# A change to a kernel

A Trainium2 kernel in Tile. Each change is traced through the code before it is run; then its result is given, and at the end why.

## The inputs

From the reference program:

~~~python
D_MODEL = 1024
BATCH = 1
SEQ = 1024
DEPTH = 1
CTX_LEN = 256
GRID_W = 64
N_MOD = 6
EPS = 1e-6
GLA_HEADS = 4
GLA_DK = 64
GLA_DV = 128
GLA_LR = 16
GLA_TAU = 16.0
GLA_CHUNK = 64
ML_HEADS = 4
ML_DH = 128
ML_CHUNK = 64
CONV_K = 3
N_GROUPS = 4
EXP_PER_GROUP = 8
N_EXPERTS = N_GROUPS * EXP_PER_GROUP
TOP_K = 2
D_EXPERT = 512
MOE_BLOCK = 128
GLA_QK_W = GLA_HEADS * GLA_DK
GLA_V_W = GLA_HEADS * GLA_DV
ML_W = ML_HEADS * ML_DH
MIX_W = GLA_V_W + ML_W
IN_SPLITS = (GLA_QK_W, GLA_QK_W, GLA_V_W, GLA_V_W, 2 * GLA_LR, 2 * ML_W, ML_W, ML_W, 2 * ML_HEADS, 2 * ML_HEADS)
IN_W = sum(IN_SPLITS)
MIX_WIDTH = 512
N_BRANCH = 4
MLA_HEADS = 8
QK_NOPE = 64
QK_ROPE = 32
V_HEAD = 64
Q_LORA = 384
KV_LORA = 256
ROPE_THETA = 10000.0
Q_BLOCK = 128
POOL_WINDOWS = (2, 4, 8, 16)
POOL_GROUP = MIX_WIDTH // 4
SSD_HEADS = 8
SSD_HEADDIM = 64
SSD_GROUPS = 2
SSD_STATE = 64
SSD_CHUNK = 128
CONV_WIDTH = 4
SSD_XBC = SSD_HEADS * SSD_HEADDIM + 2 * SSD_GROUPS * SSD_STATE
LRU_BLOCKS = 8
def setup_inputs(seed=0):
    out = dict(first_inputs(seed))
    for name, value in second_inputs(seed + 1).items():
        if name != "x":
            out[name + "_2"] = value
    return out
def setup_inputs(seed=0):
    import zlib
    import numpy as np
    out = dict(_drawn_inputs(seed))
    spreads = {}
    factors = {'ml_conv_b': 8.0,
     'ml_i_b': 8.0,
     'ml_norm_g': 3.014,
     'router_group_b': 3.49,
     'router_expert_b': 4.253,
     'q_norm_2': 8.0,
     'kv_norm_2': 8.0,
     'ssd_conv_b_2': 48.168,
     'ssd_d_2': 39.336,
     'lru_conv_b_2': 12.986,
     'lru_b_a_2': 200.0,
     'lru_b_i_2': 64.0,
     'g_ple_2': 200.0,
     'pool_scale_2': 5.961,
     'ssd_dt_bias_2': 64.0,
     'ssd_a_log_2': 8.0,
     'ssd_norm_2': 8.0,
     'lru_w_a_2': 2.925,
     'g_mlp_2': 3.628}
    for name, (base, spread) in spreads.items():
        noise = np.random.default_rng([zlib.crc32(name.encode()), seed]).standard_normal(out[name].shape)
        drawn = base * np.exp(spread * noise) if base else spread * noise
        out[name] = __import__('jax').numpy.asarray(drawn.astype(out[name].dtype))
    for name, factor in factors.items():
        out[name] = (out[name] * factor).astype(out[name].dtype)
    return out
~~~

## The kernel

This version passes the check below. Parts that the changes do not touch are left out, as marked.

~~~python
from contextlib import ExitStack
import numpy as np
import concourse.bass as bass
import concourse.tile as tile
from concourse import mybir
F32 = mybir.dt.float32
F32R = mybir.dt.float32r
BF16 = mybir.dt.bfloat16
I32 = mybir.dt.int32
AF = mybir.ActivationFunctionType
OP = mybir.AluOpType
AX = mybir.AxisListType
PSUM = bass.MemoryType.PSUM
EPS = 1e-6
NEG = -1e30
BLOCKS = ((128,) * 3 + (64,), (128,) * 2 + (64,), (128, 64)) + ((128,),) * 5 + ((64,),) * 10 + ((32,),) * 11 + ((64,), (32,), (32,))
# ... lines 17 to 23 stand in the diff
    v = np.asarray(v).reshape(-1)
    return v.reshape(-1, 128).T
def _ttile(w):
    k, m = w.shape
# ... lines 28 to 34 left out
def _layout(inp):
# ... lines 36 to 42 left out
    gq, gk, gv, gg, glr, mqk, mv, mo, mi, mf = np.split(
# ... lines 44 to 57 left out
    def put(name, a):
        CV[name] = (sum(c.shape[1] for c in cv), a.shape[1])
        cv.append(a)
# ... lines 61 to 84 left out
    cap = np.float32([sum(b) for b in BLOCKS] + [0] * 96)
    base = np.float32([128 * sum(len(b) for b in BLOCKS[:i]) for i in range(32)] + [0] * 96)
    number = p + 1e5 * np.maximum(p - (31 - FIXED), 0)
# ... lines 88 to 90 left out
    o["rtc"] = np.concatenate([np.stack([cap, base, 128 * NB - cap, p, number, 5000 + 2 * p], 1), token.reshape(128, 32),
                               np.tile(number[:32], (128, 1))], 1).astype(np.float32)
# ... lines 93 to 98 left out
    o["ew"] = np.concatenate([g["expert_w_in"][0], g["expert_w_out"][0]], 1).reshape(32, 12, 128, 1024)
# ... lines 100 to 102 left out
    c_q, c_kv, k_r, u_pool, z, xbc, dt, lru_g, lru_x, gates = np.split(G["w_in"], pts, axis=1)
# ... lines 104 to 110 left out
    for h in range(8):
        n, r = uq[:, h, :64], uq[:, h, 64:]
        rs = np.concatenate([r[:, 16:], r[:, :16]], 1)
        uqt.append(_ttile(np.concatenate([n, r, rs] if h % 2 == 0 else [r, rs, n], 1)))
# ... lines 115 to 120 left out
    for j, n in enumerate(("lru_w_a", "lru_w_i")):
# ... lines 122 to 135 left out
class Kern:
    def __init__(self, es, tc, I, O, taps):
# ... lines 138 to 140 left out
        self.dr = es.enter_context(tc.tile_pool(name="dram", bufs=1, space=bass.MemoryType.DRAM))
        self.n = 0
        self.consts()
    def pool(self, es, name, bufs, **k):
        return es.enter_context(self.tc.tile_pool(name=name, bufs=bufs, reuse_waits="tile", **k))
    def tap(self, name, src, view=None):
# ... lines 147 to 150 left out
        pool = es.enter_context(self.tc.tile_pool(name="ps", bufs=1, space=PSUM, reuse_waits="tile"))
# ... lines 152 to 154 left out
    def psum(self, tag="p", shape=(128, 512)):
        pool, n = self.bk[tag]
        return pool.tile(list(shape), F32, tag="b" + tag, name="p" + tag, bufs=n)
    def consts(self):
# ... lines 159 to 163 left out
        self.ident = cp.tile([128, 128], F32, name="ident")
        nc.vector.tensor_scalar(self.ident, it, 0.0, None, op0=OP.is_equal)
# ... lines 166 to 170 left out
        self.cle = cp.tile([128, 128], F32, name="cle")
        nc.vector.tensor_scalar(self.cle, it, 0.0, NEG, op0=OP.is_lt, op1=OP.mult)
# ... lines 173 to 185 left out
    def split(self, hi, lo, src, eng=None):
        self.nc.scalar.activation(hi, src, AF.Copy)
        (eng or self.nc.vector).tensor_tensor(lo, src, hi.bitcast(F32), op=OP.subtract)
# ... lines 189 to 197 left out
    def load_t(self, pl, src, kn=8, raw_bufs=2, bufs=2, tag="t"):
        raw = pl.tile([128, kn, 128], F32, tag=tag + "raw", name="traw", bufs=raw_bufs)
        self.nc.sync.dma_start(raw, src)
        hi = pl.tile([128, kn, 128], F32R, tag=tag + "hi", name="thi", bufs=bufs)
        lo = pl.tile([128, kn, 128], F32R, tag=tag + "lo", name="tlo", bufs=bufs)
        self.split(hi, lo, raw)
        return raw, hi, lo
    def proj_t(self, W, H, ntok, evac, kn=8, tag="d"):
        _, hi, lo = W
# ... lines 207 to 212 left out
    def load_n(self, pl, src, n=4, raw_bufs=3, bufs=6, rp=None, engs=()):
        out = []
        for i in range(n):
            raw = (rp or pl).tile([128, 2, 512], F32, tag="nraw", name="nraw", bufs=raw_bufs)
            self.nc.sync.dma_start(raw, src[i])
            hi = pl.tile([128, 2, 512], F32R, tag="nhi", name="nhi", bufs=bufs)
            lo = pl.tile([128, 2, 512], F32R, tag="nlo", name="nlo", bufs=bufs)
# ... lines 220 to 222 left out
    def tok_n(self, p, W, H, t, kn=8):
        s = slice(t * 128, t * 128 + 128)
        for k in range(kn):
            _, hi, lo = W[k // 2]
            self.mm3(p, (H[0][:, k, s], H[1][:, k, s]), (hi[:, k % 2], lo[:, k % 2]), k == 0, k == kn - 1)
    def bcast_load(self, dst, src, off, n):
        self.nc.sync.dma_start(dst, bass.AP(tensor=src.tensor, offset=src.offset + off, ap=[[0, dst.shape[0]], [1, n]]))
    def phase_a(self, keep):
# ... lines 231 to 245 left out
        with ExitStack() as es:
# ... lines 247 to 252 left out
            wp = self.pool(et, "wAT", 2)
            with ExitStack() as e2:
# ... lines 255 to 372 left out
                cs = tp.tile([128, 8, 256], F32, tag="ada", name="cs", bufs=5)
# ... lines 374 to 386 left out
            self.sm = kp.tile([72, 1280], F32, name="sm")
            sp = self.pool(et, "sAT", 2)
# ... lines 389 to 397 left out
            for j in range(8):
# ... lines 399 to 403 left out
                raw = sp.tile([128, 16, 64], F32, tag="craw", name="craw")
# ... lines 405 to 458 left out
            sp = self.pool(es, "sAN", 2)
            wp = self.pool(es, "wAN", 2)
# ... lines 461 to 463 left out
            for j in range(4):
                W = self.load_n(wp, I["wAN"][j], raw_bufs=1, bufs=5)
                if j < 2:
                    pcx = [self.psum() for _ in range(2)]
                    for k in range(8):
                        for t in range(2):
                            c = slice(t * 128, t * 128 + 128)
                            _, hi, lo = W[k // 2]
# ... lines 472 to 513 left out
        ps = self.psum()
# ... lines 515 to 539 left out
    def step(self, d, j):
# ... lines 541 to 581 left out
    def gla_prep(self, gp, p, d, qkf):
# ... lines 583 to 591 left out
        T = gp.tile([128, 8, 128], F32, tag=f"T{d}", name="T")
# ... lines 593 to 675 left out
        ps = self.psum()
# ... lines 677 to 701 left out
        ps = self.psum()
# ... lines 703 to 716 left out
        ps = self.psum()
# ... lines 718 to 766 left out
    def mlstm_out(self, pl, c, ip):
# ... lines 768 to 777 left out
        at = pl.tile([128, 4, 128], F32, tag="at", name="at", bufs=2)
# ... lines 779 to 781 left out
        for d in range(2):
            pu = self.psum("s")
# ... lines 784 to 787 left out
            D = pl.tile([128, 4, 128], F32, tag="D", name="D", bufs=2)
# ... lines 789 to 820 left out
        W = []
# ... lines 822 to 902 left out
    def first(self):
        nc, I = self.nc, self.I
        with ExitStack() as e1:
# ... lines 906 to 912 left out
                self.SM = self.pool(e1, "sm", 1).tile([128, 8, 8, 129], F32, name="SM", bufs=1)
# ... lines 914 to 937 left out
            with ExitStack() as e3:
# ... lines 939 to 941 left out
                wp = [self.pool(e3, f"wO{j}", 1, side="right") for j in range(3)]
# ... lines 943 to 960 left out
    def top2(self, pl, t):
# ... lines 962 to 964 left out
        def first(mx, at, vals):
# ... lines 966 to 972 left out
        V.scalar_tensor_tensor(g(e), o[:, :4, None].to_broadcast([128, 4, 8]), 1e30, g(self.L[:, t, 4:]), op0=OP.mult, op1=OP.add)
        first(m1, i1, e)
        V.tensor_scalar(o, fm, i1, None, op0=OP.is_equal)
        V.scalar_tensor_tensor(e, o, -3e30, e, op0=OP.mult, op1=OP.add)
        first(m2, i2, e)
        V.scalar_tensor_tensor(self.eM[:, t], fm, i2, o, op0=OP.is_equal, op1=OP.add)
        V.tensor_tensor(self.eC[:, t + 1], self.eC[:, t], self.eM[:, t], op=OP.add)
    def route(self, rp):
# ... lines 981 to 991 left out
        pc, pk, pr, pt = [self.psum() for _ in range(4)]
        nc.tensor.matmul(pc[:, :32], self.ones, C[:, 8], start=True, stop=True)
        nc.tensor.matmul(pc[:32, 32:33], C[:, 8], self.ones[:, :1], start=True, stop=True)
        be = lambda x: x[:, None, :].to_broadcast([128, 8, 32])
        oh = [T(128, 8, 32, tag=f"oh{j}") for j in range(2)]
        for j in range(2):
            V.tensor_tensor(oh[j], be(self.fm), self.top[:, 2 * j + 3, :, None].to_broadcast([128, 8, 32]), op=OP.is_equal)
# ... lines 999 to 1001 left out
        less, more, at, rc = T(32, 32), T(32, 32), T(32, 32), T(32, 1)
# ... lines 1003 to 1005 left out
        V.tensor_scalar(at, fo[:32, :32], rc, None, op0=OP.is_equal)
        nc.tensor.matmul(pk[:32, :32], self.ones[:32, :32], less, start=True, stop=True)
        nc.tensor.matmul(pk[:1, 32:64], part[:32], at, start=True, stop=True)
        rank = T(32, 32)
        V.tensor_scalar(rank, pk[:32, :32], part[:32], None, op0=OP.is_equal)
        self.ord = self.mk.tile([1, 32], I32, name="ord")
        V.tensor_copy(self.ord, pk[:1, 32:64])
        V.tensor_scalar(cnt, pc[:, :32], 127.0, None, op0=OP.add)
        for i, c in enumerate((capc, basec, novc)):
            tm = nc.tensor.matmul(pk[:, 64 + i * 32:96 + i * 32], c[:32].to_broadcast([32, 128]), rank, start=True, stop=True)
        pcap, pbase, pnov = [pk[:, 64 + i * 32:96 + i * 32] for i in range(3)]
        fl = lambda x: x.rearrange("p t e -> p (t e)")
        with self.tc.issue_after(tm.ins):
# ... lines 1019 to 1043 left out
        for j in range(2):
            E = P if j else V
            a, e, b = T(128, 8, 128, dt=BF16), T(128, 8, NT, dt=BF16, tag=f"oh{j}"), T(128, 8, 2, NT, dt=BF16)
            V.tensor_tensor(a, fo[:, None, :].to_broadcast([128, 8, 128]), row[:, :, j, None].to_broadcast([128, 8, 128]),
                            op=OP.is_equal)
            V.tensor_tensor(e, fo[:, None, :NT].to_broadcast([128, 8, NT]), blk[:, :, j, None].to_broadcast([128, 8, NT]),
                            op=OP.is_equal)
            E.tensor_tensor(b, e[:, :, None, :].to_broadcast([128, 8, 2, NT]),
                            tok[:, :, j, :, None].to_broadcast([128, 8, 2, NT]), op=OP.mult)
# ... lines 1053 to 1056 left out
        free = T(128, NT)
        V.tensor_scalar(free, pt[:, :NT], 0.0, big, op0=OP.is_equal, op1=OP.mult)
        V.scalar_tensor_tensor(free, pt[:, NT:2 * NT], 256.0, free, op0=OP.mult, op1=OP.add)
        V.scalar_tensor_tensor(self.tabf, pt[:, :NT], -1.0, free, op0=OP.add, op1=OP.add)
# ... lines 1061 to 1063 left out
        last = V.tensor_scalar(self.gidx, self.sidx, 1, None, op0=OP.arith_shift_right)
        with self.tc.issue_after(last.ins):
# ... lines 1066 to 1075 left out
            gm, _, m1, _, m2, _ = [self.top[:, i] for i in range(6)]
            ex, gs, e2, den = T(128, 8, 4), T(128, 8), T(128, 8), T(128, 8)
            V.tensor_tensor(ex, self.L[:, :, 0:4], gm[:, :, None].to_broadcast([128, 8, 4]), op=OP.subtract)
# ... lines 1079 to 1085 left out
            V.tensor_tensor(self.wt[:, :, 0], gs, den, op=OP.mult)
            V.tensor_tensor(self.wt[:, :, 1], self.wt[:, :, 0], e2, op=OP.mult)
        self.iof = fo[:, :NT]
    def gather(self, n, xg, g_idx, s_idx):
# ... lines 1090 to 1117 stand in the diff
            for i in range(4):
                k = q * 4 + i
# ... lines 1120 to 1143 stand in the diff
        self.scatter(128, y, s_idx)
    def block_packed(self, pl, W, xg, s_idx):
        nc = self.nc
        one = lambda shape, name, dt=F32R: pl.tile(shape, dt, tag=name, name=name, bufs=1)
        lo, hi = slice(0, 64), slice(64, 128)
        def packed(name, kn, src):
            pt = self.psum("y128")
            for i in range(kn):
                nc.tensor.transpose(pt[:, i * 64:i * 64 + 64], src[lo, i * 128:i * 128 + 128], self.ident[lo, lo])
            v = pt[:, :kn * 64].rearrange("p (i t) -> p i t", i=kn)
            x = one([128, kn, 128], name)
            self.split(x[:, :, lo], x[:, :, hi], v)
# ... lines 1156 to 1170 stand in the diff
        ga = one([128, 512], "ga", F32)[lo]
        for j in range(2):
# ... lines 1173 to 1180 stand in the diff
        for j in range(2):
            c = slice(j * 512, j * 512 + 512)
            whole(y[lo, c], p[j], y[lo, c])
        self.scatter(64, y, s_idx)
    def block_plain(self, pl, W, n, xg, s_idx, ps):
        nc = self.nc
# ... lines 1187 to 1192 stand in the diff
                k = q * 4 + i
                nc.tensor.transpose(pt[:, i * 128:i * 128 + n], xg[lo, k * 128:k * 128 + 128], self.ident[lo, lo])
            src = pt.rearrange("p (i t) -> p i t", i=4)[:, :, :n]
            if q:
# ... lines 1197 to 1224 stand in the diff
        self.scatter(n, y, s_idx)
    def block_small(self, pl, W, xg, s_idx, ps):
        nc = self.nc
        one = lambda shape, name: pl.tile(shape, F32, tag=name, name=name, bufs=1)
# ... lines 1229 to 1246 stand in the diff
            return o
        pg = self.psum("g" + ps)
        yield from products(pg, x, 0, 8)
        o, ga = halves(pg, "od"), one([128, 512], "ga")
# ... lines 1251 to 1262 stand in the diff
        for i in range(2):
            nc.vector.tensor_tensor(y[:, i * 512:i * 512 + 512], o[q[i]], py[q[i]], op=OP.add)
        self.scatter(n, y, s_idx)
# ... lines 1266 to 1278 stand in the diff
        return lambda c: self.I["ew"][bass.ds(v, 1), c].rearrange("o p f -> p (o f)")
# ... lines 1280 to 1287 stand in the diff
            xg = pl.tile([128, 1024], F32, name=f"xg{len(todo)}", bufs=1) if len(todo) < xgs else todo[len(todo) - xgs][1]
            if len(todo) < xgs:
                nc.gpsimd.memset(xg, 0.0)
            todo.append((n, xg, self.gidx[:n, b:b + 1], self.sidx[:n, b:b + 1]))
        for a in todo[:xgs]:
# ... lines 1293 to 1359 stand in the diff
                nc.gpsimd.memset(xg, 0.0)
                cnt = pl.tile([128, 1], F32, name="cnt")
                nc.vector.memset(cnt, float(NB))
                end = nc.values_load(self.nblk[0:1, 0:1], min_val=0, max_val=NT - NB)
                with tc.For_i(0, end, 1):
# ... lines 1365 to 1375 left out
                    si = pl.tile([128, 1], I32, tag="si", name="si", bufs=1)
                    nc.vector.tensor_copy(si, sv)
                    gi = pl.tile([128, 1], I32, tag="gi", name="gi", bufs=1)
                    nc.vector.tensor_scalar(gi, si, 1, None, op0=OP.arith_shift_right)
# ... lines 1380 to 1386 stand in the diff
        self.tap("wt", self.wt)
    def ple_up(self, pl):
        nc, I = self.nc, self.I
        self.pwd = self.dr.tile([1024, 1024], F32, name="pwd")
        def load(src):
            r = pl.tile([128, 2, 256], F32, tag="pr", name="pr", bufs=1)
            nc.sync.dma_start(r, src)
            return r
        for h in range(2):
            ph, pq = [pl.tile([128, 2, 512], F32R, tag=n, name=n, bufs=1) for n in ("ph", "pq")]
            for i in range(2):
                s = slice(i * 256, i * 256 + 256)
                t = h * 512 + i * 256
                self.split(ph[:, :, s], pq[:, :, s], load(I["pT"][:, :, t:t + 256].rearrange("k p t -> p k t")))
            for c in range(4):
                wh, wl = [pl.tile([128, 2, 256], F32R, tag=n, name=n, bufs=1) for n in ("wh", "wl")]
                s = slice(c % 2 * 256, c % 2 * 256 + 256)
                self.split(wh, wl, load(I["wple"][c // 2, 0, :, :, s]))
                for t in range(4):
# ... lines 1406 to 1413 left out
                    yield
    def to_T(self, src, t, H, gain, tag="p"):
        nc = self.nc
        s = slice(t * 128, t * 128 + 128)
        for q in range(2):
            pt = self.psum(tag)
            for i in range(4):
                k = q * 4 + i
                nc.tensor.transpose(pt[:, i * 128:i * 128 + 128], src[:, k * 128:k * 128 + 128], self.ident)
# ... lines 1423 to 1428 left out
    def rms(self, pl, src, scr, tag="rms"):
        nc = self.nc
        s1 = pl.tile([128, 1], F32, tag=tag, name="rms", bufs=3)
        nc.scalar.activation(scr, src, AF.Square, accum_out=s1)
        self.rsq(s1, s1, 1024)
        return s1
    def combine(self, p0, pl, H, tab):
        nc, I = self.nc, self.I
        self.x2d = self.dr.tile([1024, 1024], F32, name="x2d")
        self.zd = self.dr.tile([1024, 512], F32, name="zd")
        g2 = p0.tile([128, 1024], F32, name="g2", bufs=1)
        fg = p0.tile([128, 1024], F32, name="fg", bufs=1)
        first = []
        for t in range(8):
# ... lines 1443 to 1446 left out
            if t == 0:
                nc.sync.dma_start(x, self.x1d[rows])
                self.bcast_load(g2, self.md, 3 * 1024, 1024)
                self.bcast_load(fg, I["final_norm_g"], 0, 1024)
# ... lines 1451 to 1453 left out
            if t == 0:
                self.later = [ld.ins]
# ... lines 1456 to 1462 left out
            with ExitStack() as eo:
                for f in first:
                    eo.enter_context(self.tc.issue_after(f))
                E = nc.gpsimd if t > 1 else nc.vector
                for i, c in enumerate(parts):
# ... lines 1468 to 1480 left out
                pw = nc.gpsimd.tensor_tensor(r, r, self.nhalf[:, :2], op=OP.pow)
                b = pl.tile([128, 1024], F32, tag="cb", name="cb", bufs=2)
                ts = nc.vector.tensor_scalar(b, a, r[:, 1:2], None, op0=OP.mult)
            if t == 0:
                first = [ts.ins, pw.ins]
            self.to_T(b, t, H, "g_mix")
            if t == 2:
                self.later += [ts.ins, act.ins]
# ... lines 1489 to 1522 left out
    def mla_prep(self, H, tab):
# ... lines 1524 to 1526 left out
        with ExitStack() as es:
# ... lines 1528 to 1546 left out
            def latent(pl, j0, n, gain, name, d):
                hi = pl.tile([128, n, 1024], F32R, name=name + "h")
                lo = pl.tile([128, n, 1024], F32R, name=name + "l")
# ... lines 1550 to 1604 left out
        pl = self.pool(es, "att", 1)
# ... lines 1606 to 1671 left out
    def conv4(self, pl, raw, acc, w, i, bias):
        nc = self.nc
        nc.scalar.activation(acc, raw, AF.Identity, bias=bias, scale=self.col(w, i * 4 + 3))
        for k in (2, 1, 0):
            s = 3 - k
            nc.vector.scalar_tensor_tensor(acc[:, s:], raw[:, :1024 - s], self.col(w, i * 4 + k), acc[:, s:],
                                           op0=OP.mult, op1=OP.add)
    def pooling(self, H):
        nc, I = self.nc, self.I
        with ExitStack() as es:
            pl = self.pool(es, "pool", 1)
            wp = pl.tile([128, 4, 128], F32, name="wp")
            nc.sync.dma_start(wp, I["wpool"])
# ... lines 1685 to 1689 left out
            for g in range(4):
# ... lines 1691 to 1695 left out
                src = u
                for s in range(g + 1):
                    d = 1 << s
                    o = pl.tile([128, 1024], F32, tag=f"w{s % 2}", name="ws", bufs=2)
                    nc.vector.tensor_tensor(o[:, d:], src[:, d:], src[:, :1024 - d], op=OP.add)
                    nc.vector.tensor_copy(o[:, :d], src[:, :d])
                    src = o
                d_ = pl.tile([128, 1024], F32, tag="d", name="d", bufs=2)
                nc.vector.scalar_tensor_tensor(d_[:, w:], src[:, w:], 1.0 / w, u[:, w:], op0=OP.mult, op1=OP.subtract)
                nc.vector.tensor_tensor(d_[:, :w], src[:, :w], tf[:, :w], op=OP.mult)
                nc.vector.tensor_tensor(d_[:, :w], d_[:, :w], u[:, :w], op=OP.subtract)
                y = pl.tile([128, 1024], F32, tag="y", name="y", bufs=2)
                for h in range(2):
                    p = self.psum()
                    nc.tensor.matmul(p, wp[:, g], d_[:, h * 512:h * 512 + 512], start=True, stop=True)
                    nc.scalar.activation(y[:, h * 512:h * 512 + 512], p, AF.Copy, scale=self.col("pool_scale", g))
                nc.sync.dma_start(self.yd[1][:, g], y)
    def softplus(self, pl, out, z, tag, neg=False):
# ... lines 1714 to 1730 left out
    def lru(self, H):
        nc, I = self.nc, self.I
        with ExitStack() as es:
# ... lines 1734 to 1739 left out
            for j in range(4):
                raw = pl.tile([128, 1024], F32, tag="lraw", name="lraw", bufs=2)
                def ev(h, p):
                    nc.scalar.activation(raw[:, h * 512:h * 512 + 512], p, AF.Copy)
                self.proj_t(self.tile2(12 + j), H, 1024, ev)
                xc = pl.tile([128, 1024], F32, tag="lxc", name="lxc", bufs=2)
                self.conv4(pl, raw, xc, "lcw", j, self.col("lru_conv_b", j))
# ... lines 1747 to 1773 left out
    def ssd(self, H):
        nc, I = self.nc, self.I
        with ExitStack() as es:
# ... lines 1777 to 1780 left out
            for j in range(6):
                raw = pl.tile([128, 1024], F32, tag="sraw", name="sraw", bufs=2)
                def ev(h, p):
                    nc.scalar.activation(raw[:, h * 512:h * 512 + 512], p, AF.Copy)
                self.proj_t(self.tile2(6 + j), H, 1024, ev)
                self.conv4(pl, raw, xT[:, j], "scw", j, self.col("ssd_conv_b", j))
# ... lines 1787 to 1790 left out
            nc.vector.tensor_scalar(dt, dt, rv[:64, 2:3], None, op0=OP.add)
            R = pl.tile([64, 2, 128], F32, name="R")
            self.softplus(pl, R[:, 0], dt, "ssp")
            ah = pl.tile([64, 1], F32, name="ah")
# ... lines 1795 to 1800 stand in the diff
            nc.tensor.transpose(ps[:1, 128:192], R[:, 1, 127:128], self.ident[:64, :64])
            dtc = pl.tile([128, 64], F32, name="dtc")
            nac = pl.tile([128, 64], F32, name="nac")
            eac = pl.tile([128, 64], F32, name="eac")
            ar = pl.tile([1, 64], F32, name="ar")
            nc.vector.tensor_copy(dtc, ps[:, 0:64])
            nc.vector.tensor_scalar(nac, ps[:, 64:128], -1.0, None, op0=OP.mult)
# ... lines 1808 to 1812 left out
            nc.vector.tensor_tensor(dec, nac, pb[:, :64], op=OP.add)
# ... lines 1814 to 1820 left out
            self.bcast_load(db, I["ssd_d"], 0, 8)
# ... lines 1822 to 1825 left out
            for c in range(8):
# ... lines 1827 to 1830 left out
                for i in range(4):
                    nc.tensor.transpose(px[:, i * 128:i * 128 + 128], xT[:, i, s], self.ident)
                nc.tensor.transpose(pB[:, :128], xT[:, 4, s], self.ident)
# ... lines 1834 to 1836 left out
                nc.scalar.activation(bn, pB[:, :128], AF.Copy)
                col = lambda t: t[:, c:64:8, None].to_broadcast([128, 8, 64])
                xd = pl.tile([128, 512], F32, tag="xd", name="xd", bufs=2)
                xe = pl.tile([128, 512], F32, tag="xe", name="xe", bufs=2)
# ... lines 1841 to 1856 stand in the diff
                for g in range(2):
                    r = slice(g * 64, g * 64 + 64)
                    pc = self.psum()
                    nc.tensor.matmul(pc[:, :128], xT[r, 4, s], xT[r, 5, s], start=True, stop=True)
                    nc.vector.tensor_tensor(D[:, g * 4:g * 4 + 4], D[:, g * 4:g * 4 + 4],
                                            pc[:, None, :128].to_broadcast([128, 4, 128]), op=OP.mult)
                    if c:
                        p = self.psum()
                        nc.tensor.matmul(p[:, :256], xT[r, 5, s], S[r], start=True, stop=True)
                        yo.append(p)
                for h in range(8):
                    nc.tensor.matmul(py[:, h * 64:h * 64 + 64], D[:, h], xd[:, h * 64:h * 64 + 64], start=True, stop=True)
                y = pl.tile([128, 512], F32, tag="sy", name="sy", bufs=2)
                nc.vector.tensor_tensor(h8(y), h8(xn), db[:, :, None].to_broadcast([128, 8, 64]), op=OP.mult)
                nc.vector.tensor_tensor(y, y, py, op=OP.add)
                if c:
                    t = pl.tile([128, 512], F32, tag="st", name="st", bufs=1)
                    for g in range(2):
                        nc.vector.tensor_tensor(h8(t)[:, g * 4:g * 4 + 4], yo[g][:, :256].rearrange("p (h d) -> p h d", h=4),
                                                eac[:, g * 32 + c:g * 32 + c + 25:8, None].to_broadcast([128, 4, 64]), op=OP.mult)
                    nc.vector.tensor_tensor(y, y, t, op=OP.add)
                if c < 7:
# ... lines 1879 to 1885 left out
                    else:
                        nc.vector.tensor_tensor(Sn.rearrange("p (h d) -> p h d", h=4), S.rearrange("p (h d) -> p h d", h=4),
                                                dS[:, :, c:c + 1].to_broadcast([128, 4, 64]), op=OP.mult)
# ... lines 1889 to 1897 left out
                for i in range(4):
                    nc.tensor.transpose(pt[:, i * 128:i * 128 + 128], y[:, i * 128:i * 128 + 128], self.ident)
                nc.vector.tensor_tensor(yt, pt.rearrange("p (i t) -> p i t", i=4),
                                        self.col("ssd_norm", 0, 4)[:, :, None].to_broadcast([128, 4, 128]), op=OP.mult)
                nc.sync.dma_start(self.yd[2][:, :, s], yt)
    def gates(self, H, fill):
        nc = self.nc
        for n, b in enumerate((1, 3, 2, 0)):
            for j in range(8):
# ... lines 1907 to 1911 left out
                if n * 8 + j > 20:
                    for _ in range(2):
                        next(fill, None)
    def merge(self, M):
        nc, I = self.nc, self.I
        with ExitStack() as es:
            pls = [self.pool(es, f"merge{i}", 1) for i in range(2)]
            for n, b in enumerate((1, 3, 2, 0)):
# ... lines 1920 to 1922 left out
                for i in range(4):
                    yr = pls[0].tile([128, 1024], F32, tag="yr", name="yr", bufs=2)
                    nc.sync.dma_start(yr, self.yd[b][:, i])
                    self.split(yh[:, i], yl[:, i], yr)
                for j in range(8):
                    sg = []
                    for h in range(2):
                        sg.append(pls[0].tile([128, 512], F32, tag="sg", name="sg", bufs=3))
# ... lines 1931 to 1943 left out
        pl = self.pool(es, "out2", 1)
# ... lines 1945 to 1961 left out
    def ff(self, es, pools, H, X):
        nc, I = self.nc, self.I
        pl = self.pool(es, "ff", 1)
        pools.append(pl)
        for g in range(16):
# ... lines 1967 to 1969 left out
            for i in range(2):
                raw = pl.tile([128, 1024], F32, tag="fraw", name="fraw", bufs=2)
                nc.sync.dma_start(raw, I["ff2"][g, :, i])
                hi = pl.tile([128, 1024], F32R, tag="fhi", name="fhi", bufs=3)
                lo = pl.tile([128, 1024], F32R, tag="flo", name="flo", bufs=3)
# ... lines 1975 to 1996 left out
        W = [self.load_n(p, I["wpg"][j], raw_bufs=1, bufs=4, rp=p1) for j, p in enumerate((p1, p2))]
# ... lines 1998 to 2031 left out
    def second(self):
# ... lines 2033 to 2036 left out
        with ExitStack() as e1:
# ... lines 2038 to 2064 left out
            with ExitStack() as e2:
                wp = self.pool(e2, "wO2", 1, side="right")
# ... lines 2067 to 2109 left out
~~~

## The check

Each version is built for the chip and then run in the instruction-level simulator with its race detector on. The run must end, and the outputs must be finite and agree with the reference within bounds. A version can fail by a data race, a semaphore race, a deadlock, NaN or inf, wrong values, a read of memory that it has not written, or a refusal by the build. The simulator fills memory that was never written with NaN and refuses most reads of bytes that still belong to an earlier tile. Tile gives a tile its slot at its first write; tiles of one tag take their slots in the order in which the code first writes them, while other ready work may be reordered; a deadlock over slots is found when the kernel is built.

## Change 1, to the kernel above

~~~diff
--- before.py
+++ after.py
@@ -17,7 +17,10 @@
 FIXED = 3
 NB = sum(len(b) for b in BLOCKS)
 NT = 64
-MANY = (30, 29, 3, 4, 0, 5, 1, 6, 2, 7)
+MANY = (30, 29, 0, 1, 2, 3, 4, 5, 6, 7)
+FEW = (31,) + tuple(range(8, 29))
+PLACES = {"ew": 10, "ehi": 12, "elo": 12, "eraw": 4}
+TWELFTH, LANDING = 1.45, 1.5
 FIRST = (8, 10, 0, 12, 14, 4, -1, 1, 5, -2, 2, 6, 3, 7)
 DVQ = (2, 6)
 def _cols(v):
@@ -1090,28 +1093,17 @@
         self.nc.gpsimd.indirect_dma_start(out=xg[:n], out_offset=None, in_=self.h2d,
                                           in_offset=bass.IndirectOffsetOnAxis(ap=g_idx, axis=0),
                                           bounds_check=1023, oob_is_err=False)
-    def weights(self, pl, src):
-        have = {}
-        def W(c):
-            if c not in have:
-                raw = pl.tile([128, 1024], F32, tag="eraw", name="eraw", bufs=4)
-                self.nc.scalar.dma_start(raw, src(c))
-                hi = pl.tile([128, 1024], F32R, tag="ehi", name="ehi", bufs=12)
-                lo = pl.tile([128, 1024], F32R, tag="elo", name="elo", bufs=12)
-                self.split(hi, lo, raw)
-                have[c] = hi, lo
-            return have[c]
-        return W
     def early_weights(self, pl, src):
         W = []
         for c in range(12):
             tag = ("ehi", "elo")[c % 2]
-            W.append(pl.tile([128, 1024], F32, tag=tag, name=tag, bufs=12))
+            W.append(pl.tile([128, 1024], F32, tag=tag, name=tag, bufs=PLACES[tag]))
             self.nc.sync.dma_start(W[c], src(c))
-        return W.__getitem__
+        return W
     def block(self, pl, W, xg, s_idx):
         nc = self.nc
         one = lambda shape, name, dt=F32R: pl.tile(shape, dt, tag=name, name=name, bufs=1)
+        yield 0.9, 2.2, ()
         xh, xl = one([128, 8, 128], "xh"), one([128, 8, 128], "xl")
         for q in range(2):
             pt = self.psum("y128")
@@ -1120,24 +1112,23 @@
                 nc.tensor.transpose(pt[:, i * 128:i * 128 + 128], xg[:, k * 128:k * 128 + 128], self.ident)
             s = slice(q * 4, q * 4 + 4)
             self.split(xh[:, s], xl[:, s], pt.rearrange("p (i t) -> p i t", i=4))
-        yield
         pg, pu = self.psum("g128"), self.psum("g128")
         for k in range(8):
+            yield 1.37, 2.2 * (k == 7), (k,)
             self.pair((pg, pu), (xh[:, k], xl[:, k]), W(k), k == 0, k == 7)
-            yield
         ga = one([128, 512], "ga", F32)
         nc.scalar.activation(ga, pg, AF.Silu)
         nc.vector.tensor_tensor(ga, ga, pu, op=OP.mult)
+        yield 0.44, 1.6, ()
         pt = self.psum("y128")
         for i in range(4):
             nc.tensor.transpose(pt[:, i * 128:i * 128 + 128], ga[:, i * 128:i * 128 + 128], self.ident)
         ah, al = one([128, 4, 128], "ah"), one([128, 4, 128], "al")
         self.split(ah, al, pt.rearrange("p (i t) -> p i t", i=4))
-        yield
         py = [self.psum("y128") for _ in range(2)]
         for k in range(4):
+            yield 1.37, 0, (8 + k,)
             self.pair(py, (ah[:, k], al[:, k]), W(8 + k), k == 0, k == 3)
-            yield
         y = one([128, 1024], "ey", F32)
         nc.scalar.activation(y[:, :512], py[0], AF.Copy)
         nc.vector.tensor_copy(y[:, 512:], py[1])
@@ -1156,15 +1147,15 @@
             return x
         def products(p, x, k0, kn):
             for k in range(kn):
+                yield 0.92, 4.2 * (k0 + k == 7), (k0 + k,)
                 for i, w in enumerate(W(k0 + k)):
                     for j in range(2):
                         nc.tensor.matmul(p[j], x[:, k], w[:, j * 512:j * 512 + 512], start=k + i == 0, stop=k == kn - 1 and i == 1)
-                yield
         def whole(out, p, t):
             nc.scalar.activation(t, p[hi], AF.Copy)
             nc.vector.tensor_tensor(out, t, p[lo], op=OP.add)
+        yield 0.6, 1.6, ()
         x = packed("xh", 8, xg)
-        yield
         p = [self.psum("g128") for _ in range(2)]
         yield from products(p, x, 0, 8)
         g = one([64, 2, 512], "xl", F32)
@@ -1173,8 +1164,8 @@
             whole(g[:, j], p[j], g[:, j])
         nc.scalar.activation(ga, g[:, 0], AF.Silu)
         nc.vector.tensor_tensor(ga, ga, g[:, 1], op=OP.mult)
+        yield 0.3, 1.6, ()
         a = packed("ah", 4, ga)
-        yield
         p = [self.psum("y128") for _ in range(2)]
         yield from products(p, a, 8, 4)
         y = one([128, 1024], "ey", F32)
@@ -1187,6 +1178,7 @@
         one = lambda shape, name: pl.tile(shape, F32, tag=name, name=name, bufs=1)
         lo, hi = slice(0, n), slice(n % 128, n % 128 + n)
         x = one([128, 8, n], "xh")
+        yield 0.95, 1.5, ()
         for q in range(2):
             pt = self.psum("y" + ps)
             for i in range(4):
@@ -1197,28 +1189,27 @@
                 nc.vector.tensor_copy(x[:, 4:], src)
             else:
                 nc.scalar.activation(x[:, :4], src, AF.Copy)
-        yield
         pg, pu = self.psum("g" + ps), self.psum("g" + ps)
         for k in range(8):
+            yield 0.88, 2.0 * (k == 7), (k,)
             w = W(k)
             nc.tensor.matmul(pg[lo], x[:, k], w[:, :512], start=k == 0, stop=k == 7)
             nc.tensor.matmul(pu[hi], x[:, k], w[:, 512:], start=k == 0, stop=k == 7)
-            yield
         ga = one([128, 512], "ga")
         nc.scalar.activation(ga[hi], pg[lo], AF.Silu)
         nc.vector.tensor_tensor(ga[hi], ga[hi], pu[hi], op=OP.mult)
+        yield 0.44, 1.2, ()
         pt = self.psum("y" + ps)
         for i in range(4):
             nc.tensor.transpose(pt[:, i * 128:i * 128 + n], ga[hi, i * 128:i * 128 + 128], self.ident[hi, hi])
         a = one([128, 4, n], "ah")
         nc.vector.tensor_copy(a, pt.rearrange("p (i t) -> p i t", i=4)[:, :, :n])
-        yield
         py = [self.psum("y" + ps) for _ in range(2)]
         for k in range(4):
+            yield 0.88, 0, (8 + k,)
             w = W(8 + k)
             nc.tensor.matmul(py[0][lo], a[:, k], w[:, :512], start=k == 0, stop=k == 3)
             nc.tensor.matmul(py[1][hi], a[:, k], w[:, 512:], start=k == 0, stop=k == 3)
-            yield
         y = one([n, 1024], "ey")
         nc.scalar.activation(y[:, :512], py[0][lo], AF.Copy)
         nc.vector.tensor_copy(y[:, 512:], py[1][hi])
@@ -1229,18 +1220,18 @@
         q = [slice(i * 32, i * 32 + 32) for i in range(4)]
         n, m = 32, slice(0, 64)
         x = one([128, 8, n], "xh")
+        yield 0.45, 1.2, ()
         pt = self.psum("y" + ps)
         for k in range(8):
             nc.tensor.transpose(pt[:, k * n:k * n + n], xg[:n, k * 128:k * 128 + 128], self.ident[:n, :n])
         nc.scalar.activation(x, pt[:, :8 * n].rearrange("p (k t) -> p k t", k=8), AF.Copy)
-        yield 1
         def products(p, v, k0, kn):
             for k in range(0, kn, 2):
+                yield 0.88, 3.5 * (k0 + k == 6), (k0 + k, k0 + k + 1)
                 w = [W(k0 + k), W(k0 + k + 1)]
                 for j in range(4):
                     nc.tensor.matmul(p[q[j]], v[:, k + j // 2], w[j // 2][:, j % 2 * 512:j % 2 * 512 + 512], start=k == 0,
                                      stop=k == kn - 2)
-                yield 2
         def halves(p, tag):
             o = one([64, 512], tag)
             nc.scalar.activation(o, p[64:], AF.Copy)
@@ -1251,12 +1242,12 @@
         nc.vector.tensor_tensor(o, o, pg[m], op=OP.add)
         nc.scalar.activation(ga[q[1]], o[q[0]], AF.Silu)
         nc.vector.tensor_tensor(ga[q[1]], ga[q[1]], o[q[1]], op=OP.mult)
+        yield 0.25, 1.0, ()
         pt = self.psum("y" + ps)
         for i in range(4):
             nc.tensor.transpose(pt[:, i * n:i * n + n], ga[q[1], i * 128:i * 128 + 128], self.ident[q[1], q[1]])
         a = one([128, 4, n], "ah")
         nc.vector.tensor_copy(a, pt[:, :4 * n].rearrange("p (i t) -> p i t", i=4))
-        yield 1
         py = self.psum("g" + ps)
         yield from products(py, a, 8, 4)
         o, y = halves(py, "od"), one([n, 1024], "ey")
@@ -1266,13 +1257,6 @@
     def scatter(self, n, y, s_idx):
         self.nc.gpsimd.indirect_dma_start(out=self.y2d, out_offset=bass.IndirectOffsetOnAxis(ap=s_idx, axis=0),
                                           in_=y[:n], in_offset=None, bounds_check=2047, oob_is_err=False)
-    def plain_weights(self, pl, src, bufs, ahead=0):
-        def load(c):
-            w = pl.tile([128, 1024], F32, tag="ew", name="ew", bufs=bufs)
-            self.nc.sync.dma_start(w, src(c))
-            return w
-        have = [load(c) for c in range(ahead)]
-        return lambda c: have[c] if c < ahead else load(c)
     def expert(self, v):
         if isinstance(v, int):
             return lambda c: self.I["ew"][v, c]
@@ -1280,8 +1264,8 @@
     def place(self, i):
         if i >= 32 - FIXED:
             return i
-        return (self.nc.scalar if i < 8 else self.nc.sync).value_load(self.ord[0:1, i:i + 1], min_val=0, max_val=31)
-    def blocks(self, pl, xgs, order, load, ps, pace):
+        return self.nc.sync.value_load(self.ord[0:1, i:i + 1], min_val=0, max_val=31)
+    def blocks(self, pl, xgs, order, W, ps):
         nc, todo = self.nc, []
         for i, j in order:
             b, n = sum(len(r) for r in BLOCKS[:i]) + j, BLOCKS[i][j]
@@ -1293,67 +1277,104 @@
             self.gather(*a)
         for u, (i, j) in enumerate(order):
             n, xg, _, s_idx = todo[u]
-            if j == 0:
-                W = load(i)
+            w = lambda c, i=i: W[i, c]
             if n == 32:
-                steps = self.block_small(pl, W, xg, s_idx, ps)
+                steps = self.block_small(pl, w, xg, s_idx, ps)
             elif i < 8:
-                steps = self.block(pl, W, xg, s_idx) if n == 128 else self.block_packed(pl, W, xg, s_idx)
+                steps = self.block(pl, w, xg, s_idx) if n == 128 else self.block_packed(pl, w, xg, s_idx)
             else:
-                steps = self.block_plain(pl, W, n, xg, s_idx, ps)
-            for w in steps:
-                yield (w or 1) * pace(i, j)
-            if u + xgs < len(todo):
-                self.gather(*todo[u + xgs])
+                steps = self.block_plain(pl, w, n, xg, s_idx, ps)
+            for k, step in enumerate(steps):
+                if k == 1 and u + xgs < len(todo):
+                    self.gather(*todo[u + xgs])
+                yield step + (i, j == len(BLOCKS[i]) - 1)
+    def run_experts(self, streams, orders, W, pools):
+        nc, tc = self.nc, self.tc
+        cur = nc.cur_bb.bb
+        first = len(cur.instructions)
+        number, src = {}, lambda i, c: number[i](c)
+        queue = [[(i, c) for i in o for c in range(12) if (i, c) not in W] for o in orders]
+        there = {k: 0.0 for k in W}
+        free, raws = [], []
+        t, bus, cut, ready = 0.0, 0.0, 0.0, [0.0, 0.0]
+        def load(s):
+            nonlocal bus
+            if not queue[s]:
+                return
+            i, c = queue[s].pop(0)
+            if i not in number:
+                number[i] = self.expert(self.place(i))
+            if s:
+                w = W[i, c] = pools[1].tile([128, 1024], F32, tag="ew", name="ew", bufs=PLACES["ew"])
+                nc.sync.dma_start(w, src(i, c))
+            else:
+                w = pools[0].tile([128, 1024], F32, tag="eraw", name="eraw", bufs=PLACES["eraw"])
+                nc.sync.dma_start(w, src(i, c))
+            bus = max(t, bus) + TWELFTH
+            if s:
+                there[i, c] = bus + LANDING
+            else:
+                raws.append((i, c, w, bus + LANDING))
+        def splits(now):
+            nonlocal cut
+            while raws and free and max(raws[0][3], free[0], cut) <= now:
+                i, c, raw, at = raws.pop(0)
+                cut = max(at, free.pop(0), cut) + 1.3
+                hi, lo = [pools[0].tile([128, 1024], F32R, tag=n, name=n, bufs=PLACES[n]) for n in ("ehi", "elo")]
+                self.split(hi, lo, raw)
+                W[i, c] = hi, lo
+                there[i, c] = cut + 1.3
+                load(0)
+        for _ in range(PLACES["eraw"]):
+            load(0)
+        steps = [next(s, None) for s in streams]
+        while any(steps):
+            splits(t)
+            at = [max([t, ready[s]] + [there.get((p[3], c), 1e9) for c in p[2]]) if p else 1e9 for s, p in enumerate(steps)]
+            s = int(at[1] <= at[0] + 0.05)
+            if at[s] > t + 0.25:
+                t += 0.2
+                continue
+            length, pause, cs, i, last = steps[s]
+            t = max(t, at[s]) + length
+            ready[s] = t + pause
+            steps[s] = next(streams[s], None)
+            for c in cs if last else ():
+                if s == 1:
+                    load(1)
+                elif i < 8 or c % 2:
+                    free.append(t)
+        assert not raws and not queue[0] and not queue[1]
+        before = {}
+        for ins in cur.instructions[first:]:
+            if ins.engine in before:
+                tc.add_manual_dep(ins, before[ins.engine], mybir.DependencyInfo(mybir.DependencyClass.NoSync, mybir.DependencyReason.DATA),
+                                  reason="order of the experts")
+            before[ins.engine] = ins.name
     def moe(self):
         nc, I, tc = self.nc, self.I, self.tc
         self.y2d = self.dr.tile([2048, 1024], F32, name="y2d")
         with ExitStack() as es:
             with ExitStack() as e1:
                 sp = self.pool(e1, "ews", 1)
-                W = {31: self.plain_weights(sp, self.expert(31), 10, 10)}
+                W = {}
+                for c in range(PLACES["ew"]):
+                    W[31, c] = sp.tile([128, 1024], F32, tag="ew", name="ew", bufs=PLACES["ew"])
+                    nc.sync.dma_start(W[31, c], self.expert(31)(c))
                 sm = self.pool(e1, "m64", 1)
                 wp = self.pool(e1, "ewt", 1)
                 with ExitStack() as e2:
                     self.banks(e2, p=4)
                     self.route(self.pool(e2, "route", 1))
                     for e in (30, 29):
-                        W[e] = self.early_weights(wp, self.expert(e))
+                        W.update({(e, c): w for c, w in enumerate(self.early_weights(wp, self.expert(e)))})
                 pl = self.pool(e1, "m128", 1)
                 self.banks(es, g128=2, y128=2, g64=2, y64=2)
                 self.tap("sidx", self.sidx)
                 self.tap("ord", self.ord)
-                def load(i):
-                    if i in W:
-                        return W[i]
-                    src = self.expert(self.place(i))
-                    return self.weights(wp, src) if i < 8 else self.plain_weights(sp, src, 10)
-                def pace(i, j):
-                    return 0.8 if i >= 8 else 1.7 if j == 0 else 1.56 if BLOCKS[i][j] == 128 else 1.08
-                idle, t = [], 0.0
-                for i in MANY:
-                    for j in range(len(BLOCKS[i])):
-                        if j or i >= 8:
-                            idle.append((t, t + 14 * pace(i, j)))
-                        t += 14 * pace(i, j)
-                left = {n: [i for i in range(8, 29) if BLOCKS[i] == (n,)] for n in (32, 64)}
-                order = [31]
-                while left[32] or left[64]:
-                    a = 14.0 * len(order)
-                    free = sum(max(0.0, min(e, a + 14) - max(s, a)) for s, e in idle)
-                    n = 32 if free > 7 else 64
-                    order.append((left[n] or left[96 - n]).pop(0))
-                streams = [self.blocks(pl, 1, [(i, j) for i in MANY for j in range(len(BLOCKS[i]))], load, "128", pace),
-                           self.blocks(sm, 2, [(i, 0) for i in order], load, "64", lambda i, j: 1.0)]
-                time = [0.0, 0.0]
-                while streams:
-                    i = time.index(min(time))
-                    step = next(streams[i], None)
-                    if step is None:
-                        streams.pop(i)
-                        time.pop(i)
-                    else:
-                        time[i] += step
+                streams = [self.blocks(pl, 1, [(i, j) for i in MANY for j in range(len(BLOCKS[i]))], W, "128"),
+                           self.blocks(sm, 2, [(i, 0) for i in FEW], W, "64")]
+                self.run_experts(streams, (MANY, FEW), W, (wp, sp))
             with ExitStack() as e2:
                 pl = self.pool(e2, "over", 1)
                 xg = pl.tile([128, 1024], F32, name="xg", bufs=1)
@@ -1380,7 +1401,12 @@
                     nc.vector.tensor_scalar(cnt, cnt, 1.0, None, op0=OP.add)
                     v = nc.sync.value_load(ei[0:1, 0:1], min_val=0, max_val=31)
                     self.gather(128, xg, gi, si)
-                    for _ in self.block_plain(pl, self.plain_weights(pl, self.expert(v), 4), 128, xg, si, "128"):
+                    def load(c):
+                        w = pl.tile([128, 1024], F32, tag="ew", name="ew", bufs=4)
+                        nc.sync.dma_start(w, src(c))
+                        return w
+                    src = self.expert(v)
+                    for _ in self.block_plain(pl, load, 128, xg, si, "128"):
                         pass
         self.rt_es.close()
         self.tap("y2", self.y2d)
@@ -1795,6 +1821,9 @@
             nc.scalar.activation(ah, rv[:64, 3:4], AF.Exp)
             nc.vector.tensor_scalar(dt, R[:, 0], ah, -1.0, op0=OP.mult, op1=OP.mult)
             nc.vector.tensor_tensor_scan(R[:, 1], self.ones[:64], dt, 0.0, op0=OP.mult, op1=OP.add)
+            rd = self.dr.tile([8, 8, 128], F32, name="rd")
+            for h in range(8):
+                nc.sync.dma_start(rd[:, h], R[h * 8:h * 8 + 8, 1])
             ps = self.psum()
             for i in range(2):
                 nc.tensor.transpose(ps[:, i * 64:i * 64 + 64], R[:, i], self.ident[:64, :64])
@@ -1841,16 +1870,10 @@
                 nc.vector.tensor_tensor(h8(xd), h8(xn), col(dtc), op=OP.mult)
                 nc.vector.tensor_tensor(h8(xe), h8(xn), col(dec), op=OP.mult)
                 D = pl.tile([128, 8, 128], F32, tag="D", name="D", bufs=2)
-                for q in range(2):
-                    pu = self.psum()
-                    for i in range(4):
-                        r = (q * 4 + i) * 8 + c
-                        nc.tensor.matmul(pu[:, i * 128:i * 128 + 128], self.ident[:64, r:r + 1].to_broadcast([64, 128]), R[:, 1],
-                                         start=True, stop=True)
-                    for i in range(4):
-                        r = (q * 4 + i) * 8 + c
-                        nc.vector.scalar_tensor_tensor(D[:, q * 4 + i], pu[:, i * 128:i * 128 + 128], nac[:, r:r + 1], self.cle,
-                                                       op0=OP.add, op1=OP.min)
+                self.bcast_load(D.rearrange("p h t -> p (h t)"), rd, c * 1024, 1024)
+                for i in range(8):
+                    r = i * 8 + c
+                    nc.vector.scalar_tensor_tensor(D[:, i], D[:, i], nac[:, r:r + 1], self.cle, op0=OP.add, op1=OP.min)
                 nc.scalar.activation(D, D, AF.Exp)
                 py = self.psum()
                 yo = []
~~~

### Trace

1. The diff, hunk by hunk.
 - Constants: `MANY` reordered; `FEW`, `PLACES`, `TWELFTH` and `LANDING` added.
 - `weights` and `plain_weights` removed; `early_weights` returns a list.
 - `block`, `block_packed`, `block_plain`, `block_small`: yields now come before the work, as (length, pause, chunks).
 - `place`: all expert numbers are loaded on sync.
 - `blocks`: the gather moves to k == 1. `run_experts` is new: tags eraw, ehi, elo, ew, and a NoSync chain per engine.
 - `moe`: ten ew tiles of expert 31 preloaded; the two streams are handed over. Overflow loop: a local `load` with 4 ew slots.
 - `ssd`: DRAM tile `rd` [8,8,128], eight stores, and a broadcast load into `D` replacing matmuls into PSUM.

2. Do the orders cover every expert? BLOCKS has 4-, 3- and 2-block experts 0 to 2, then 5 of 128 (3 to 7), 10 of 64 (8 to 17), 11 of 32 (18 to 28), and 29 = 64, 30 = 31 = 32. `MANY` covers 30, 29, 0..7; `FEW` covers 31, 8..28. All 32 appear once. The table column is computed from i and j, so order does not alter it.

3. Is each weight tile present when used? `w = lambda c, i=i: W[i, c]` binds i. A step is picked only when `there.get((p[3], c), 1e9)` is near t; p is (length, pause, chunks, i, last), so p[3] is i. `there` is set only after the load or split was emitted. Types agree: 29, 30 and `FEW` hold one F32 tile, experts 0 to 7 hold `hi, lo`.

4. ew slots. Ten tiles of 31 fill ten slots. queue[1] starts (31,10), (31,11), (8,0). The first product step of 31 names chunks (0,1); `steps[s] = next(streams[s], None)` emits its matmuls, and only then `load(1)` runs twice, into the two slots just read. A middle trip of a 64 block names one chunk and loads one. There are 22*12 = 264 calls for 2+21*12 = 254 entries; the last ten return at `if not queue[s]`. Every load follows the readers of the slot it needs.

5. ehi and elo slots. Early tiles of 30 and 29 alternate tags, six each per expert, so 12 + 12 are full. `elif i < 8 or c % 2` records one free pair after each odd chunk, when the even chunk's reader was emitted too: 12 pairs for expert 0's 12 splits. Expert 0 has four blocks and `last` is true only at j == 3, so nothing is freed while a later block needs it. Expert 1's chunk 0 then takes expert 0's chunk 0 pair. Frees total 12+96 for 96 splits. eraw begins with four loads; each further `load(0)` follows a split, the reader of the oldest raw. The assert holds: 254 and 96 are consumed.

6. Can the Python loop spin for ever? If the stream picked, the earlier of the two, is more than 0.25 ahead of t, t grows by 0.2 and `splits(t)` runs again. Expert 0's first chunk needs raw landing and a free from 30; 30's chunks are at 0.0. With stream 1 finished, at[1] is 1e9; if at[0] is also 1e9, time advances until a split fills `there`. It terminates.

7. Can the chain deadlock? It makes each instruction follow the previous traced one of its engine. The call gives the later `ins` and the earlier name, matching the from/to form in which a NoSync edge goes from the later instruction to the one it follows. All data edges and slot releases from steps 4 and 5 also point backwards in the traced order, so all edges agree with one total order and no cycle forms.

8. Gather at k == 1, xgs = 1: does it overwrite `xg` too early? When the second step spec arrives, the first step's work is traced. In `block` that holds both transpose halves; in `block_packed` the whole `packed("xh", 8, xg)`; in `block_plain` both q; in `block_small` all eight transposes. No later line reads xg. The next gather's write waits on those transposes through Tile. With xgs = 2 tile u is reused by u+2, likewise. Rows a gather skips hold the memset or earlier finite rows.

9. PSUM tags: g128, y128, g64, y64 at two banks each make 8, and each stream owns its tags. In `block`, y128 serves two x transposes, one ga transpose, then two py; each third use follows a split of an earlier one. The moved `x = one(...)` before a yield changes nothing, as its slot comes at the first write.

10. `place` on sync: both loads of `run_experts` issue on `nc.sync`, so register and DMA share an engine. `number` keeps 29 Python values; the printed lines do not show register lifetime tied to Python references, and each is used by 12 DMAs only. The overflow `load` reads `src`, assigned before the generator runs.

11. `rd`: row r of `R` is head*8 + c by the removed `r = (q * 4 + i) * 8 + c`. `rd[:, h]` takes `R[h * 8:h * 8 + 8, 1]`, [8,128], so rd[c,h,t] = R[h*8+c,1,t]. The read at offset c*1024, length 1024, with step 0 over 128 partitions gives D[:, h, t] the same value: c = 0 takes 0..1023, c = 4 takes 4096..5119, c = 7 ends at 8191 of 8192 elements. Then D = min(D + nac[r], cle), as before, in place at identical bytes.

12. Is the DRAM read ordered after the eight stores? The Trainium skill's DMA page says the same queue does not order dependent DMAs; a completion wait must. The access is rebuilt by `bass.AP(tensor=src.tensor, ...)`, which keeps the tile's tensor, so Tile sees write then read and puts the wait. The stores follow the scan into R[:, 1] the same way. `D` has two slots; load c+2 waits for the readers of D(c). DMA touches no PSUM here, and removing `pu` only lowers bank demand.

13. Weighing: slots, frees and indices close with their counts. The riskiest new access is the broadcast read of `rd`, closed by the kept `tensor=src.tensor` and the layout of step 11; the remaining doubt is the builder's handling of the manual chain and held registers. The forecast is that the version runs and agrees.

Verdict before the run: it passes the check (chance of passing: 77 in 100).

### Result

The version passed the check. It also gave the right result on a Trainium2 chip.

## Why change 1 passed

A near version was refused by the build:

~~~text
ValueError: only gpsimd can initiate dmas that cast (dtypes that differ, or float32r to float32r), but attempted to cast in_=AP(tensor=DRamTensorHandle(name='in_ew', shape=VecI64([32, 12, 128, 1024]), dtype=dt.float32r, base_partition=0, manual_sbuf_range=None, manual_base_name=None, donated_from=None), offset=RuntimeValue(val=BinaryOp(left=RuntimeValue(val=RegisterHandle(name="SP_tmp_load_ord_6289_6446", engine=SP), min_val=0, max_val=31, guaranteed_mod_val=0, out_of_modulus=1), right=RuntimeValue(val=1572864, min_val=1572864, max_val=1572864, guaranteed_mod_val=0, out_of_modulus=1572864), op=mult), min_val=0, max_val=48758784, guaranteed_mod_val=0, out_of_modulus=1572864), ap=[[1024, 128], [cut]
~~~

From that version to this one (the hunks that bear on the fault; 2 others are left out):

~~~diff
--- before.py
+++ after.py
@@ -20,5 +20,5 @@
 MANY = (30, 29, 0, 1, 2, 3, 4, 5, 6, 7)
 FEW = (31,) + tuple(range(8, 29))
-PLACES = {"ew": 10, "ehi": 12, "elo": 16}
+PLACES = {"ew": 10, "ehi": 12, "elo": 12, "eraw": 4}
 TWELFTH, LANDING = 1.45, 1.5
 FIRST = (8, 10, 0, 12, 14, 4, -1, 1, 5, -2, 2, 6, 3, 7)
@@ -1310,6 +1309,6 @@
                 nc.sync.dma_start(w, src(i, c))
             else:
-                w = pools[0].tile([128, 1024], F32R, tag="elo", name="elo", bufs=PLACES["elo"])
-                nc.sync.dma_start(w, src(i, c).bitcast(F32R))
+                w = pools[0].tile([128, 1024], F32, tag="eraw", name="eraw", bufs=PLACES["eraw"])
+                nc.sync.dma_start(w, src(i, c))
             bus = max(t, bus) + TWELFTH
             if s:
@@ -1319,12 +1318,13 @@
         def splits(now):
             nonlocal cut
-            while raws and his and max(raws[0][3], his[0], cut) <= now:
-                i, c, lo, at = raws.pop(0)
-                cut = max(at, his.pop(0), cut) + 1.3
-                hi = pools[0].tile([128, 1024], F32R, tag="ehi", name="ehi", bufs=PLACES["ehi"])
-                self.split(hi, lo, lo.bitcast(F32))
+            while raws and free and max(raws[0][3], free[0], cut) <= now:
+                i, c, raw, at = raws.pop(0)
+                cut = max(at, free.pop(0), cut) + 1.3
+                hi, lo = [pools[0].tile([128, 1024], F32R, tag=n, name=n, bufs=PLACES[n]) for n in ("ehi", "elo")]
+                self.split(hi, lo, raw)
                 W[i, c] = hi, lo
                 there[i, c] = cut + 1.3
-        for _ in range(room[0]):
+                load(0)
+        for _ in range(PLACES["eraw"]):
             load(0)
         steps = [next(s, None) for s in streams]
~~~

The place where this could most easily have broken at build time is the load of a routed expert's weights in `run_experts`. Its tile is `pools[0].tile([128, 1024], F32, tag="eraw", name="eraw", bufs=PLACES["eraw"])`, and `nc.sync.dma_start(w, src(i, c))` reads `ew` with no bitcast, so both sides stay float32. The rounding to F32R happens afterwards on chip: `self.split(hi, lo, raw)` writes `hi` through a ScalarE copy and `lo` through a subtraction.

The near version loaded straight into an F32R `elo` tile with `src(i, c).bitcast(F32R)`, from the same sync queue. Its message refuses "float32r to float32r" on any engine but gpsimd, and names `in_ew` as float32r with an SP register as offset, which fits this load. The message gives the rule; the Trainium skill's DMA page agrees that a float32r destination always casts and that casts need SWDGE.

The separate F32 tag costs no space: 12 + 12 + 4 tiles against 12 + 16, each 28. Slots also hold, because `load(0)` follows the split that read the oldest `eraw` tile. The near run says nothing about the order of the experts or the `rd` read; there the pass is the evidence.

The trace in hindsight. The forecast was right. Steps 4, 5 and 7 decided it, with step 12 for the DRAM read. None tested the dtypes on the two sides of the new `eraw` DMA, the fault that the near version met; step 3 notes F32 only for the plain tiles.

Step 9 is false: "The moved `x = one(...)` before a yield"; those lines are unchanged context, and the yields were moved. Step 10 is false: "`number` keeps 29 Python values"; it keeps 30 entries, 8 for experts 0 to 7, 21 for 8 to 28 and expert 31, and of these 29 rest on registers. Expert 31's entry serves 2 DMAs, not "12 DMAs only".

Step 10 left register lifetime open and step 7 rested on the edge's direction; the pass settles both for this build.

To carry over. When a weight load is moved to another tile or tag, check the dtype on both sides of the DMA against the issuing queue: a float32r destination counts as a cast, even from a float32r source, and sync may not issue it.
